# A change to a kernel

A Trainium2 kernel in raw Bass. Each change is traced through the code before it is run; then its result is given, and at the end why.

## The inputs

From the reference program:

~~~python
D_MODEL = 1024
BATCH = 1
SEQ = 512
DEPTH = 2
HEAD_DIM = 64
ROPE_THETA = 500000.0
NORM_EPS = 1e-6
Q_BLOCK = 128
A_HEADS = 4
A_Q_DIM = A_HEADS * 2 * HEAD_DIM
A_K_DIM = A_HEADS * 2 * HEAD_DIM
A_V_DIM = A_HEADS * 2 * HEAD_DIM
B_HEADS = 8
B_Q_DIM = B_HEADS * HEAD_DIM
B_KV_DIM = HEAD_DIM
IDX_HEADS = 4
IDX_DIM = 32
IDX_Q_DIM = IDX_HEADS * IDX_DIM
IDX_TOPK_MAX = 256
C_HEADS = 8
C_DIM = C_HEADS * HEAD_DIM
MOBA_BLOCK = 256
MOBA_TOPK = 3
MOBA_Q_CHUNK = 64
N_BRANCH = 3
BRANCH_WIDTH = 512
GATE_DIM = N_BRANCH * D_MODEL
IN_SPLIT = (A_Q_DIM, A_K_DIM, A_V_DIM,
            B_Q_DIM, B_KV_DIM, B_KV_DIM, IDX_Q_DIM, IDX_DIM, IDX_HEADS,
            C_DIM, C_DIM, C_DIM,
            GATE_DIM)
D_IN = (A_Q_DIM + A_K_DIM + A_V_DIM + B_Q_DIM + 2 * B_KV_DIM + IDX_Q_DIM + IDX_DIM
        + IDX_HEADS + 3 * C_DIM + GATE_DIM)
D_FF = -(-8 * D_MODEL // (3 * 256)) * 256
kernel_name = "hybrid_diff_dsa_moba_gated_block"
_drawn_inputs = setup_inputs
def setup_inputs(seed: int = 0) -> dict:
    key = jax.random.key(seed)
    ks = jax.random.split(key, 14)
    f32 = jnp.float32
    x = jax.random.normal(ks[0], (BATCH, SEQ, D_MODEL), f32)
    offset = jax.random.randint(ks[1], (BATCH, 1), 0, 1024, dtype=jnp.int32)
    positions = (offset + jnp.arange(SEQ, dtype=jnp.int32)[None, :]).astype(jnp.int32)
    w_in = jax.random.normal(ks[2], (DEPTH, D_MODEL, D_IN), f32) * D_MODEL ** -0.5
    w_branch = jax.random.normal(ks[3], (DEPTH, N_BRANCH, BRANCH_WIDTH, D_MODEL), f32) * BRANCH_WIDTH ** -0.5
    w_out = jax.random.normal(ks[4], (DEPTH, D_MODEL, D_MODEL), f32) * D_MODEL ** -0.5
    lambda_q1 = jax.random.normal(ks[5], (DEPTH, HEAD_DIM), f32) * 0.1
    lambda_k1 = jax.random.normal(ks[6], (DEPTH, HEAD_DIM), f32) * 0.1
    lambda_q2 = jax.random.normal(ks[7], (DEPTH, HEAD_DIM), f32) * 0.1
    lambda_k2 = jax.random.normal(ks[8], (DEPTH, HEAD_DIM), f32) * 0.1
    subln_g = 1.0 + 0.02 * jax.random.normal(ks[9], (DEPTH, 2 * HEAD_DIM), f32)
    norm_g = 1.0 + 0.02 * jax.random.normal(ks[10], (DEPTH, 4, D_MODEL), f32)
    w_ffn_in = jax.random.normal(ks[11], (DEPTH, D_MODEL, 2 * D_FF), f32) * D_MODEL ** -0.5
    w_ffn_out = jax.random.normal(ks[12], (DEPTH, D_FF, D_MODEL), f32) * D_FF ** -0.5
    return {"x": x, "positions": positions, "w_in": w_in, "w_branch": w_branch,
            "w_out": w_out, "lambda_q1": lambda_q1, "lambda_k1": lambda_k1,
            "lambda_q2": lambda_q2, "lambda_k2": lambda_k2, "subln_g": subln_g,
            "norm_g": norm_g, "w_ffn_in": w_ffn_in, "w_ffn_out": w_ffn_out}
def setup_inputs(seed=0):
    import zlib
    import numpy as np
    out = dict(_drawn_inputs(seed))
    spreads = {}
    factors = {}
    for name, (base, spread) in spreads.items():
        noise = np.random.default_rng([zlib.crc32(name.encode()), seed]).standard_normal(out[name].shape)
        drawn = base * np.exp(spread * noise) if base else spread * noise
        out[name] = __import__('jax').numpy.asarray(drawn.astype(out[name].dtype))
    for name, factor in factors.items():
        out[name] = (out[name] * factor).astype(out[name].dtype)
    return out
~~~

## The kernel

This version passes the check below. Parts that the changes do not touch are left out, as marked.

~~~python
import math
from contextlib import ExitStack
import numpy as np
import concourse.bass as bass
from concourse import mybir
from concourse.alu_op_type import AluOpType as ALU
P = 128
DEPTH, SEQ, D = 2, 512, 1024
KD = D // P
NT = SEQ // P
HD = 64
NPAIR = 4
WIDTH = 512
KW = WIDTH // P
FF = 2816
KF = FF // P
TOPK = min(256, SEQ // 4)
EPS = 1e-6
SCALE = HD ** -0.5
GCOLS = 2048
ARENA_KIB = 95
BIG = 1e30
TAKEN = -3e38
G_MISC = 0
G_QKV = (3, 15, 23)
G_GATE = (9, 17, 29)
G_BRANCH = (13, 21, 33)
G_OUT = 35
G_FIN = 39
G_FOUT = 61
NG = 72
T_MISC = 0
T_QKV = (4, 24, 36)
T_BRANCH = (16, 28, 48)
T_FIN = 56
NTILE = 100
RING = 4
GATE_BANK = 3
SRING = 3
TILES_OF = dict([(0, 2), (1, 1), (2, 1)]
# ... lines 41 to 43 left out
TILE_DONE, NACC = [], 0
# ... lines 45 to 51 left out
ACC_FIN = TILE_DONE[T_FIN][1]
assert len(TILE_DONE) == NTILE
Y_DONE = ([("tile", m // 2 + 1) if m % 2 == 0 else ("group", G_OUT + m // 2) for m in range(KD)],
          [("tile", KD // 2 + m + 1) if m < KD - 1 else ("group", NG - 1) for m in range(KD)])
NY = KD // 2 + KD - 1
X0 = 16
ROPE_AT = (11, 15, 23)
NROPE = 23
NIDX = 3
UNITS = NPAIR * NT
NU = 3 * UNITS
MAPS = 2 * UNITS
NM = 3 * MAPS
ROUNDS = TOPK // 8
WMASK = [0, 2 * P, 5 * P, 9 * P]
NBC = 2 * UNITS
C_INV64, C_SGN64, C_INV32, C_SGN32, NCONST = 0, 1, 2, 3, 4
def lam_init(layer):
    return 0.8 - 0.6 * math.exp(-0.3 * layer)
def two_pi_parts():
    left, parts = 2 * math.pi, []
    for _ in range(3):
        step = 2.0 ** (math.floor(math.log2(left)) - 7)
        parts.append(math.floor(left / step) * step)
        left -= parts[-1]
    return parts + [left]
def trunk(nc, x_in, pos_in, w_in, lam_in, subg_in, g_in, const_in, out):
    f32, f32r, bf16, i32 = mybir.dt.float32, mybir.dt.float32r, mybir.dt.bfloat16, mybir.dt.int32
    ACT = mybir.ActivationFunctionType
    X = mybir.AxisListType.X
    ctx = ExitStack()
    with ctx:
        def sb(name, shape, dt=f32):
            return ctx.enter_context(nc.sbuf_tensor(name, shape, dt))
        def sem(name):
            return ctx.enter_context(nc.semaphore(name))
        x = sb("x", [P, KD, SEQ])
        hhi = sb("hhi", [P, KD, SEQ], f32r)
        hlo = sb("hlo", [P, KD, SEQ], f32r)
# ... lines 91 to 93 left out
        cos64, sin64, cos32, sin32 = (sb(n, [P, SEQ]) for n in ("cos64", "sin64", "cos32", "sin32"))
# ... lines 95 to 123 left out
        def at(name, kib, shape, dt=f32):
            return nc.alloc_sbuf_tensor_at(name, shape, dt, offset=arena_at + kib * 1024)
# ... lines 126 to 137 left out
        yhi = at("yhi", 46, [P, KW, SEQ], f32r)
        ylo = at("ylo", 54, [P, KW, SEQ], f32r)
# ... lines 140 to 147 left out
        ps = ctx.enter_context(nc.psum_tensor("ps", [P, 8, SEQ], f32))
# ... lines 149 to 154 left out
        group_done = [sem(f"group_done{s}") for s in range(2)]
        acc_ready = sem("acc_ready")
        acc_free = [sem(f"acc_free{b}") for b in range(RING)]
# ... lines 158 to 165 left out
        ynorm_ready, yt_ready, yhi_ready, y_split = sem("ynorm_ready"), sem("yt_ready"), sem("yhi_ready"), sem("y_split")
        m_split = sem("m_split")
        act_split = sem("act_split")
        gate_ready, gate_free, sig_ready = sem("gate_ready"), sem("gate_free"), sem("sig_ready")
        def units():
            for u in range(UNITS):
                yield u, u // NT, u % NT, (u % NT + 1) * P
# ... lines 173 to 192 left out
        def _(pool):
# ... lines 194 to 205 left out
            with pool.Fori(1, DEPTH * NG // 2 + 1) as j:
                for s in range(2):
                    pool.wait_ge(whi_ready[s], j)
                    pool.tensor_tensor(wlo[s][:], raw[s][:], whi[s][:].bitcast(f32), ALU.subtract).then_inc(w_ready[s], 1)
        @block.tensor
        def _(pe):
            pe.wait_ge(consts_made, 11)
            def group_wait(l, g):
                pe.wait_ge(w_ready[g % 2], l * (NG // 2) + g // 2 + 1)
            def bank_wait(l, t):
                if t >= RING:
                    pe.wait_ge(acc_free[t % RING], l * (NTILE // RING) + t // RING)
            def product(dst, terms, rhs, ready=None):
                rhi, rlo = rhs
                n = len(terms)
                for i, (wh, wl, c) in enumerate(terms):
                    if ready is not None:
                        pe.wait_ge(h_ready, ready + (c + 1))
                    pe.matmul(dst, wh, rhi(c), start=(i == 0), stop=False)
                    pe.matmul(dst, wh, rlo(c), start=False, stop=False)
                    last = pe.matmul(dst, wl, rhi(c), start=False, stop=(i == n - 1))
                return last
            def cols(s, kk, width, c0, n):
                o = kk * width + c0
                return whi[s][:, o:o + n], wlo[s][:, o:o + n]
            h = (lambda c: hhi[:, c, :], lambda c: hlo[:, c, :])
            y = (lambda c: yhi[:, c, :], lambda c: ylo[:, c, :])
            m_ = (lambda c: mhi[:, c, :], lambda c: mlo[:, c, :])
            def feature_tiles(l, g, t, n=2, nk=KD, width=256, rhs=h, ready=None):
                group_wait(l, g)
                for i in range(n):
                    bank_wait(l, t + i)
                    last = product(ps[:, (t + i) % RING, :],
                                   [(*cols(g % 2, kk, width, i * P, P), kk) for kk in range(nk)], rhs, ready)
                    last.then_inc(group_done[g % 2] if i == n - 1 else acc_ready, 1)
            def token_tiles(l, g, t, ntile, per, width):
                group_wait(l, g)
                s = g % 2
                for i in range(ntile):
                    bank_wait(l, t + i)
                    for j in range(per):
                        tt = i * per + j
                        dst = ps[:, (t + i) % RING, j * width:(j + 1) * width]
                        for kk in range(KD):
                            hh, hl = (a[:, kk, tt * P:(tt + 1) * P] for a in (hhi, hlo))
                            wh, wl = (a[s][:, kk * 256:kk * 256 + width] for a in (whi, wlo))
                            pe.matmul(dst, hh, wh, start=(kk == 0), stop=False)
                            pe.matmul(dst, hh, wl, start=False, stop=False)
                            last = pe.matmul(dst, hl, wh, start=False, stop=(kk == KD - 1))
                    last.then_inc(group_done[s] if i == ntile - 1 else acc_ready, 1)
            def statistic(l, n, chunks=range(KD)):
                for c in chunks:
                    pe.wait_ge(sq_ready, l * 4 * KD + n * KD + c + 1)
                    if c == 0 and n % 2:
                        pe.wait_ge(y0_copied, l * 2 + n // 2 + 1)
                    pe.matmul(ps[:, 0, :], ones[:], tmp[c % 3][:], start=(c == 0), stop=(c == KD - 1)).then_inc(sq_used, 1)
            def indexer(l, i):
                pe.wait_ge(rope_ready, l * NROPE + NIDX)
                if i > 1:
                    pe.wait_ge(idx_used, l * (NT - 1) + i - 1)
                for hh in range(4):
                    r = slice(32 * hh, 32 * hh + 32)
                    mm = pe.matmul(ps[:, 4 + hh, 0:(i + 1) * P], iq[r, i * P:(i + 1) * P], ik[r, 0:(i + 1) * P],
                                   start=True, stop=True)
                mm.then_inc(idx_ready, 1)
            def logits(l, b, u, p, i, w):
                if b == 1 and i >= 1 and u < NT:
                    pe.wait_ge(mask_ready, l * (NT - 1) + i)
                for c in range(2):
                    m = 2 * u + c
                    if m >= SRING:
                        pe.wait_ge(exp_ready, l * NM + (b * MAPS + m - SRING + 1))
                    r = slice(HD * c, HD * c + HD)
                    kt = kb[r, 0:w] if b == 1 else k[r, p, 0:w]
                    bank = m % SRING
                    pe.matmul(ps[:, bank, 0:w], q[r, p, i * P:(i + 1) * P], kt, start=True, stop=False)
                    if b == 1 and i >= 1:
                        mm = pe.matmul(ps[:, bank, 0:w], identb[:], maskb[:, WMASK[i - 1]:WMASK[i]], start=False, stop=True)
                    else:
                        mm = pe.matmul(ps[:, bank, i * P:w], identb[:], causalb[:], start=False, stop=True)
                    mm.then_inc(s_ready, 1)
            def gate_half(l, b, n):
                m, half = n // 2, n % 2
                g = G_GATE[b] + m // 2
                if n % 4 == 0:
                    group_wait(l, g)
                if half == 0 and m:
                    pe.wait_ge(gate_free, l * 3 * KD + (b * KD + m))
                for kk in range(4 * half, 4 * half + 4):
                    wh, wl = cols(g % 2, kk, 256, (m % 2) * P, P)
                    dst = ps[:, GATE_BANK, :]
                    pe.matmul(dst, wh, hhi[:, kk, :], start=(kk == 0), stop=False)
                    pe.matmul(dst, wh, hlo[:, kk, :], start=False, stop=False)
                    last = pe.matmul(dst, wl, hhi[:, kk, :], start=False, stop=(kk == KD - 1))
                if half:
                    last.then_inc(group_done[g % 2] if m % 2 else gate_ready, 1)
            def pt_bank(b, u, c):
                return 4 + (u % 2 if b == 0 else c)
            def transposes(l, b, u, p, i, w):
                n = l * NU + b * UNITS + u
                if b == 0:
                    pe.wait_ge(diff_ready, l * UNITS + u + 1)
                    if u >= 2:
                        pe.wait_ge(pt0_ready, n - 1)
                else:
                    pe.wait_ge(exp_ready, l * NM + (b * MAPS + 2 * u + 2))
                    if u >= 1:
                        pe.wait_ge(pt0_ready, n)
                        pe.wait_ge(pt1_ready, l * NBC + (b - 1) * UNITS + u)
                for c in range(1 if b == 0 else 2):
                    for kb_ in range(i + 1):
                        mm = pe.transpose(ps[:, pt_bank(b, u, c), kb_ * P:(kb_ + 1) * P],
                                          prob[u % 2][:, c, kb_ * P:(kb_ + 1) * P], ident[:])
                mm.then_inc(t_ready, 1)
            def values(l, b, u, p, i, w):
                n = l * NU + b * UNITS + u
                pe.wait_ge(pt0_ready, n + 1)
                if b:
                    pe.wait_ge(pt1_ready, l * NBC + (b - 1) * UNITS + u + 1)
                if u >= 2:
                    pe.wait_ge(ytok_ready, n - 1)
                for c in range(1 if b == 0 else 2):
                    for j in range(i + 1):
                        vals = (v[:, j, p * P:(p + 1) * P], bvw[:, j, 0:HD], v[:, j, p * P + c * HD:p * P + (c + 1) * HD])[b]
                        dst = ps[:, 6 + u % 2, 0:P] if b == 0 else ps[:, 6 + u % 2, c * HD:(c + 1) * HD]
                        mm = pe.matmul(dst, pt[u % 2][:, c, j, :], vals, start=(j == 0), stop=(j == i))
                mm.then_inc(o_ready, 1)
            def attention(l, b):
                pe.wait_ge(rope_ready, l * NROPE + ROPE_AT[b])
                for bank in range(RING):
                    pe.wait_ge(acc_free[bank], l * (NTILE // RING) + T_BRANCH[b] // RING)
                every = list(units())
                for n in range(UNITS + 2):
                    if n < UNITS:
                        logits(l, b, *every[n])
                        gate_half(l, b, n)
                    if 0 <= n - 1 < UNITS:
                        transposes(l, b, *every[n - 1])
                    if 0 <= n - 2:
                        values(l, b, *every[n - 2])
            def to_features(l, b):
                for p in range(NPAIR):
                    if b == 0:
                        pe.wait_ge(ynorm_ready, l * NPAIR + p + 1)
                    else:
                        pe.wait_ge(ytok_ready, l * NU + b * UNITS + (p + 1) * NT)
                    if p >= 2:
                        pe.wait_ge(y_split, l * 3 * NPAIR + b * NPAIR + p - 1)
                    for i in range(NT):
                        mm = pe.transpose(ps[:, 4 + p % 2, i * P:(i + 1) * P], ytok[:, p * NT + i, :], ident[:])
                    mm.then_inc(yt_ready, 1)
            def branch_product(l, b):
                pe.wait_ge(y_split, l * 3 * NPAIR + (b + 1) * NPAIR)
                pe.wait_ge(gate_free, l * 3 * KD + (b + 1) * KD)
                for half in range(2):
                    feature_tiles(l, G_BRANCH[b] + half, T_BRANCH[b] + 4 * half, n=4, nk=KW, width=512, rhs=y)
            with pe.Fori(0, DEPTH) as l:
                statistic(l, 0)
                feature_tiles(l, G_MISC, T_MISC, ready=l * 2 * KD)
                feature_tiles(l, G_MISC + 1, T_MISC + 2, n=1)
                token_tiles(l, G_MISC + 2, T_MISC + 3, 1, NT, P)
                for b in range(3):
                    g, t = G_QKV[b], T_QKV[b]
                    feature_tiles(l, g, t)
                    if b == 0:
                        indexer(l, 1)
                    feature_tiles(l, g + 1, t + 2)
                    if b != 1:
                        if b == 0:
                            indexer(l, 2)
                        feature_tiles(l, g + 2, t + 4)
                        if b == 0:
                            indexer(l, 3)
                        feature_tiles(l, g + 3, t + 6)
                        token_tiles(l, g + 4, t + 8, 2, 2, 256)
                        token_tiles(l, g + 5, t + 10, 2, 2, 256)
                    attention(l, b)
                    to_features(l, b)
                    branch_product(l, b)
                for bank in range(RING):
                    pe.wait_ge(acc_free[bank], l * (NTILE // RING) + T_FIN // RING)
                pe.wait_ge(m_split, l * KD + KD)
                for g in range(4):
                    group_wait(l, G_OUT + g)
                    s = (G_OUT + g) % 2
                    for i in range(2):
                        last = product(ps[:, 2 * g + i, :], [(*cols(s, kk, 256, i * P, P), kk) for kk in range(KD)], m_)
                        last.then_inc(group_done[s] if i else y_ready, 1)
                    if g:
                        statistic(l, 1, (2 * g - 2, 2 * g - 1))
# ... lines 396 to 424 left out
                def act_static(k0):
                    return lambda kk: (ahi[:, k0 + kk, :], alo[:, k0 + kk, :])
# ... lines 427 to 441 left out
        def _(act):
# ... lines 443 to 451 left out
            def square(l, n, c, src):
                at_ = l * 4 * KD + n * KD + c
                if c >= 3:
                    act.wait_ge(sq_used, at_ - 2)
                act.activation(tmp[c % 3][:], src, ACT.Square).then_inc(sq_ready, 1)
            def deviation(l, n):
                act.wait_ge(sq_used, l * 4 * KD + (n + 1) * KD)
                act.activation(tmp[0][:], ps[:, 0, :], ACT.Sqrt, scale=1.0 / D, bias=eps[:]).then_inc(std_ready, 1)
            def pre_norm(l, n):
                for c in range(KD):
                    act.wait_ge(x_ready, l * 2 * KD + (X0 + (c + 1 if n else 0)))
                    square(l, n, c, x[:, c, :])
                deviation(l, n)
                for c in range(KD):
                    act.wait_ge(pre_ready, l * 2 * KD + (n // 2) * KD + c + 1)
                    act.activation(hhi[:, c, :], tmp[1 + c % 2][:], ACT.Copy).then_inc(hhi_ready, 1)
            def result_norm(l, n):
                for m in range(KD):
                    if n == 1 and m % 2 == 0 and m:
                        round_weights(l, G_OUT + m // 2 + 1)
                    how, count = Y_DONE[n // 2][m]
                    if how == "group":
                        act.wait_ge(group_done[count % 2], l * (NG // 2) + count // 2 + 1)
                    else:
                        act.wait_ge(y_ready, l * NY + count)
                    square(l, n, m, ps[:, m, :])
                deviation(l, n)
            def tile_wait(l, t):
                how, count = TILE_DONE[t]
                if how == "group":
                    act.wait_ge(group_done[count % 2], l * (NG // 2) + count // 2 + 1)
                else:
                    act.wait_ge(acc_ready, l * NACC + count)
            def round_weights(l, g):
                s, n = g % 2, g // 2
                act.wait_ge(raw_full[s], (l * (NG // 2) + (n + 1)) * 16)
                if n:
                    act.wait_ge(group_done[s], l * (NG // 2) + n)
                act.activation(whi[s][:], raw[s][:], ACT.Copy).then_inc(whi_ready[s], 1)
            def exponentials(l, b, u, p, i, w):
                n = l * NU + b * UNITS + u
                for c in range(2):
                    act.wait_ge(max_ready, l * NM + (b * MAPS + 2 * u + c + 1))
                    if u >= 2:
                        act.wait_ge(t_ready, n - 1)
                    act.activation(prob[u % 2][:, c, 0:w], ps[:, (2 * u + c) % SRING, 0:w], ACT.Exp,
                                   bias=negmax[:, u, c:c + 1], accum_out=esum[:, u, c:c + 1]).then_inc(exp_ready, 1)
            def keep_gate(l, b, m):
                g = G_GATE[b] + m // 2
                if m % 2:
                    act.wait_ge(group_done[g % 2], l * (NG // 2) + g // 2 + 1)
                else:
                    act.wait_ge(gate_ready, l * 3 * KD // 2 + (b * KD // 2 + m // 2 + 1))
                act.activation(gate[:, m, :], ps[:, GATE_BANK, :], ACT.Copy).then_inc(gate_free, 1)
            def copy_transposed(l, b, u, p, i, w):
                n = l * NU + b * UNITS + u
                act.wait_ge(t_ready, n + 1)
                if u >= 2:
                    act.wait_ge(o_ready, n - 1)
                bank = 4 + (u % 2 if b == 0 else 0)
                act.activation(pt[u % 2][:, 0, 0:i + 1, :], ps[:, bank, 0:w].rearrange("p (k q) -> p k q", q=P),
                               ACT.Copy).then_inc(pt0_ready, 1)
            with act.Fori(0, DEPTH) as l:
                round_weights(l, 0)
                round_weights(l, 1)
                pre_norm(l, 0)
                round_weights(l, 2)
                round_weights(l, 3)
                tile_wait(l, T_MISC + 3)
                act.activation(bvw[:].rearrange("p t n -> p (t n)"), ps[:, (T_MISC + 3) % RING, :], ACT.Copy)\
                   .then_inc(acc_free[(T_MISC + 3) % RING], 1)
                round_weights(l, 4)
                for b in range(3):
                    g, t = G_QKV[b], T_QKV[b]
                    round_weights(l, g + 2)
                    round_weights(l, g + 3)
                    if b != 1:
                        round_weights(l, g + 4)
                        round_weights(l, g + 5)
                        for n in range(4):
                            tile_wait(l, t + 8 + n)
                            vg, hf = n // 2, n % 2
                            act.activation(v[:, 2 * hf:2 * hf + 2, vg * 256:(vg + 1) * 256],
                                           ps[:, (t + n) % RING, :].rearrange("p (t n) -> p t n", t=2), ACT.Copy)\
                               .then_inc(acc_free[(t + n) % RING], 1)
                            if hf:
                                round_weights(l, g + 6 + vg)
                    every = list(units())
                    for n in range(UNITS + 3):
                        if n < UNITS:
                            exponentials(l, b, *every[n])
                        if n % 2 and n < UNITS:
                            keep_gate(l, b, n // 2)
                        if 0 <= n - 1 < UNITS:
                            copy_transposed(l, b, *every[n - 1])
                        if n % 4 == 3 and n < UNITS:
                            round_weights(l, G_GATE[b] + n // 4 + 2)
                        if b == 0 and n >= 3:
                            u = n - 3
                            if u:
# ... lines 552 to 554 left out
                    if b == 0:
                        act.wait_ge(ysq_ready, l * UNITS + UNITS)
                        act.activation(ystd[:], ysq[:], ACT.Sqrt, scale=1.0 / (2 * HD), bias=eps[:]).then_inc(ystd_ready, 1)
                    for p in range(NPAIR):
                        act.wait_ge(yt_ready, l * 3 * NPAIR + b * NPAIR + p + 1)
                        act.activation(yhi[:, p, :], ps[:, 4 + p % 2, :], ACT.Copy).then_inc(yhi_ready, 1)
                    act.wait_ge(gate_free, l * 3 * KD + (b + 1) * KD)
                    for m in range(KD):
                        act.activation(gate[:, m, :], gate[:, m, :], ACT.Sigmoid).then_inc(sig_ready, 1)
                    round_weights(l, G_BRANCH[b] + 2)
                    round_weights(l, G_BRANCH[b] + 3)
                result_norm(l, 1)
                pre_norm(l, 2)
                round_weights(l, G_FIN + 1)
                with act.Fori(0, KF // 2) as j:
                    for i in range(2):
                        act.wait_ge(acc_ready, l * NACC + j * 2 + (ACC_FIN + i))
                        act.wait_ge(acc_free[2 * i + 1], l * (NTILE // RING) + j + T_FIN // RING)
                        act.activation(tmp[i][:], ps[:, 2 * i, :], ACT.Silu)\
                           .then_inc(acc_free[2 * i], 1)
                        s, n = (G_FIN + i) % 2, (G_FIN + i + 2) // 2
                        act.wait_ge(raw_full[s], (l * (NG // 2) + j + (n + 1)) * 16)
                        act.wait_ge(group_done[s], l * (NG // 2) + j + n)
                        act.activation(whi[s][:], raw[s][:], ACT.Copy).then_inc(whi_ready[s], 1)
                for g in range(G_FOUT + 2, NG):
                    round_weights(l, g)
                result_norm(l, 3)
        @block.vector
        def _(dve):
# ... lines 584 to 613 left out
            def tile_wait(l, t):
                dve.drain()
                how, count = TILE_DONE[t]
                if how == "group":
                    dve.wait_ge(group_done[count % 2], l * (NG // 2) + count // 2 + 1)
                else:
                    dve.wait_ge(acc_ready, l * NACC + count)
            def rotate(l, t, dst, cos, sin, mask, scale=1.0):
                src = ps[:, t % RING, :]
                tile_wait(l, t)
                dve.scalar_tensor_tensor(tmp[2][:], src, scale, cos[:], ALU.mult, ALU.mult)
                dve.stream_shuffle(tmp[1][:], src, mask).then_inc(acc_free[t % RING], 1)
                dve.drain()
                dve.scalar_tensor_tensor(tmp[1][:], tmp[1][:], scale, sin[:], ALU.mult, ALU.mult)
                dve.drain()
                dve.tensor_tensor(dst, tmp[1][:], tmp[2][:], ALU.add).then_inc(rope_ready, 1)
            def inverse_deviation(l, n):
                dve.drain()
                dve.wait_ge(std_ready, l * 4 + n + 1)
                dve.reciprocal(rs[:], tmp[0][:])
                dve.drain()
# ... lines 635 to 649 left out
            def result_norm(l, n):
                dve.drain()
                dve.wait_ge(sq_ready, l * 4 * KD + n * KD + 1)
                dve.tensor_copy(y0[:], ps[:, 0, :]).then_inc(y0_copied, 1)
                inverse_deviation(l, n)
                for c in range(KD):
                    if c >= 2:
                        dve.wait_ge(x_ready, l * 2 * KD + (X0 + (n // 2) * KD + c - 1))
                    src = y0[:] if c == 0 else ps[:, c, :]
                    dve.scalar_tensor_tensor(res[c % 2][:], src, g_cur[:, n * KD + c:n * KD + c + 1], rs[:],
                                             ALU.mult, ALU.mult)
                    dve.drain()
                    dve.tensor_tensor(x[:, c, :], x[:, c, :], res[c % 2][:], ALU.add).then_inc(x_ready, 1)
            def index_scores(l, i):
                w = (i + 1) * P
                score, term = scores[:, WMASK[i - 1]:WMASK[i]], tmp[0][:, 0:w]
                dve.drain()
                dve.wait_ge(idx_ready, l * (NT - 1) + i)
                if i == 1:
                    dve.wait_ge(acc_free[(T_MISC + 3) % RING], l * (NTILE // RING) + 1)
                for hh in range(4):
                    op = dve.tensor_scalar(term if hh else score, ps[:, 4 + hh, 0:w], 0.0, bvw[:, i, HD + hh:HD + hh + 1],
                                           ALU.max, ALU.mult)
                    if hh == 3:
                        op.then_inc(idx_used, 1)
                    dve.drain()
                    if hh:
                        dve.tensor_tensor(score, score, term, ALU.add)
                        dve.drain()
                past = scores[:, WMASK[i] - P:WMASK[i]]
                dve.tensor_tensor(past, past, causal[:], ALU.add)
            def top_k_rounds(first, n):
                for r in range(first, first + n):
                    i = 1 + r // ROUNDS
                    score = scores[:, WMASK[i - 1]:WMASK[i]]
                    dve.drain()
                    dve.max(out=top8[:], in_=score)
                    dve.drain()
                    dve.match_replace(out=score, in_to_replace=top8[:], in_values=score, imm_value=TAKEN)
                    if r % ROUNDS == ROUNDS - 1:
                        dve.drain()
                        dve.tensor_scalar(maskb[:, WMASK[i - 1]:WMASK[i]], score, TAKEN / 2, -BIG, ALU.is_gt, ALU.mult)\
                           .then_inc(mask_ready, 1)
            def maxima(l, b, u, p, i, w):
                for c in range(2):
                    dve.drain()
                    m = 2 * u + c
                    dve.wait_ge(s_ready, l * NM + (b * MAPS + m + 1))
                    dve.tensor_reduce(negmax[:, u, c:c + 1], ps[:, m % SRING, 0:w], axis=X, op=ALU.max, negate=True)\
                       .then_inc(max_ready, 1)
            def after_exp(l, b, u, p, i, w):
                dve.drain()
                dve.wait_ge(exp_ready, l * NM + (b * MAPS + 2 * u + 2))
                dve.reciprocal(rinv[:, u, :], esum[:, u, :])
                if b == 0:
                    pr = prob[u % 2]
                    dve.drain()
                    dve.tensor_tensor(rinv[:, u, 1:2], rinv[:, u, 1:2], neglam[:], ALU.mult)
                    dve.tensor_scalar(pr[:, 0, 0:w], pr[:, 0, 0:w], rinv[:, u, 0:1], None, ALU.mult)
                    dve.drain()
                    dve.scalar_tensor_tensor(pr[:, 0, 0:w], pr[:, 1, 0:w], rinv[:, u, 1:2], pr[:, 0, 0:w],
                                             ALU.mult, ALU.add).then_inc(diff_ready, 1)
            def copy_transposed(l, b, u, p, i, w):
                n = l * NU + b * UNITS + u
                dve.wait_ge(t_ready, n + 1)
                if u >= 2:
                    dve.wait_ge(o_ready, n - 1)
                dve.tensor_copy(pt[u % 2][:, 1, 0:i + 1, :], ps[:, 5, 0:w].rearrange("p (k q) -> p k q", q=P)).then_inc(pt1_ready, 1)
# ... lines 718 to 724 left out
                        op = dve.tensor_scalar(ytok[:, u, c * HD:(c + 1) * HD], o[:, c * HD:(c + 1) * HD],
                                               rinv[:, u, c:c + 1], None, ALU.mult)
                op.then_inc(ytok_ready, 1)
            with dve.Fori(0, DEPTH) as l:
                dve.drain()
                dve.tensor_copy(g_cur[:], g_all[:, bass.ds(l, 1), :].rearrange("p a n -> p (a n)"))
                dve.tensor_copy(subg[:], subg_all[:, bass.ds(l, 1), :].rearrange("p a n -> p (a n)"))
# ... lines 732 to 734 left out
                rotate(l, T_MISC, kb[:], cos64, sin64, swap[64])
                rotate(l, T_MISC + 1, ik[:], cos32, sin32, swap[32])
                rotate(l, T_MISC + 2, iq[:], cos32, sin32, swap[32])
                for b in range(3):
                    t = T_QKV[b]
                    for i in range(4):
                        rotate(l, t + i, q[:, i, :], cos64, sin64, swap[64], SCALE)
                        if b == 0 and i in (1, 3):
                            index_scores(l, (i + 1) // 2)
                    if b != 1:
                        for i in range(4):
                            rotate(l, t + 4 + i, k[:, i, :], cos64, sin64, swap[64])
                            if b == 0 and i == 1:
                                index_scores(l, 3)
                    if b == 0:
                        top_k_rounds(0, 20)
                    every = list(units())
                    for n in range(UNITS + 2):
                        if 1 <= n <= UNITS:
                            after_exp(l, b, *every[n - 1])
                        if n < UNITS:
# ... lines 756 to 767 left out
                            op = dve.scalar_tensor_tensor(ytok[:, u, :], ytok[:, u, :], yrs[:, u:u + 1], subg[:], ALU.mult, ALU.mult)
                            if i == NT - 1:
                                op.then_inc(ynorm_ready, 1)
                    for p in range(NPAIR):
                        dve.wait_ge(yhi_ready, l * 3 * NPAIR + b * NPAIR + p + 1)
                        dve.tensor_tensor(ylo[:, p, :], ps[:, 4 + p % 2, :], yhi[:, p, :].bitcast(f32), ALU.subtract).then_inc(y_split, 1)
                    for m in range(KD):
                        t = T_BRANCH[b] + m
                        tile_wait(l, t)
                        dve.wait_ge(sig_ready, l * 3 * KD + (b * KD + m + 1))
                        dst = merged[:, m, :] if b == 0 else tmp[1][:]
                        dve.tensor_tensor(dst, ps[:, t % RING, :], gate[:, m, :], ALU.mult)\
                           .then_inc(acc_free[t % RING], 1)
                        if b:
                            dve.drain()
                            dve.tensor_tensor(merged[:, m, :], merged[:, m, :], tmp[1][:], ALU.add)
                        if b == 2:
                            dve.drain()
                            dve.tensor_copy(mhi[:, m, :], merged[:, m, :])
                            dve.drain()
                            dve.tensor_tensor(mlo[:, m, :], merged[:, m, :], mhi[:, m, :].bitcast(f32), ALU.subtract).then_inc(m_split, 1)
                result_norm(l, 1)
                pre_norm(l, 2)
                with dve.Fori(0, KF // 2) as j:
                    for i in range(2):
# ... lines 793 to 800 left out
                        dve.drain()
                        dve.tensor_tensor(al, tmp[2][:], ah.bitcast(f32), ALU.subtract).then_inc(act_split, 1)
                result_norm(l, 3)
def groups(a, width):
    kk = GCOLS // width
    kdim, n = a.shape
    a = a.reshape(kdim // (P * kk), kk, P, n // width, width)
    return a.transpose(3, 0, 2, 1, 4).reshape(-1, P, GCOLS)
def weight_stream(w_in, w_branch, w_out, w_ffn_in, w_ffn_out):
    stream = []
    for layer in range(DEPTH):
# ... lines 812 to 815 left out
        misc = [bk, bk, ik, ik, ik, ik, iq, iq] + ([bv] + [iw] * 16) * 2
        stream.append(groups(np.concatenate(misc, axis=1), 256))
        qkv = ([aq, ak, av], [bq], [cq, ck, cv])
        for b in range(3):
            stream.append(groups(np.concatenate(qkv[b], axis=1), 256))
            stream.append(groups(w[:, cut[-1] + b * D:cut[-1] + (b + 1) * D], 256))
            stream.append(groups(w_branch[layer, b], 512))
        stream.append(groups(w_out[layer], 256))
        fin = w_ffn_in[layer].reshape(D, 2, KF, P).transpose(0, 2, 1, 3).reshape(D, 2 * FF)
        stream += [groups(fin, 256), groups(w_ffn_out[layer], D)]
    return np.ascontiguousarray(np.concatenate(stream))
def constants():
    c = np.zeros((P, NCONST), np.float32)
    for n, inv, sgn in ((64, C_INV64, C_SGN64), (32, C_INV32, C_SGN32)):
        rot = n // 4
        freq = np.power(np.float32(500000.0), -np.arange(rot // 2, dtype=np.float32) * np.float32(2.0) / np.float32(rot))
        for p in range(P):
            if p % n < rot:
                c[p, inv] = freq[p % n % (rot // 2)]
                c[p, sgn] = -1.0 if p % n < rot // 2 else 1.0
    return c
def kernel(x, positions, w_in, w_branch, w_out, lambda_q1, lambda_k1, lambda_q2, lambda_k2, subln_g, norm_g,
# ... lines 838 to 853 left out
    args = [nc.dram_tensor(n, a.shape, mybir.dt.from_np(a.dtype), kind="ExternalInput").ap() for n, a in arrays.items()]
    out = nc.dram_tensor("out", (P, KD, SEQ), mybir.dt.float32, kind="ExternalOutput").ap()
# ... lines 856 to 860 left out
~~~

## The check

Each version is built for the chip and then run in the instruction-level simulator with its race detector on. The run must end, and the outputs must be finite and agree with the reference within bounds. A version can fail by a data race, a semaphore race, a deadlock, NaN or inf, wrong values, a read of memory that it has not written, or a refusal by the build. The simulator fills memory that was never written with NaN and refuses most reads of bytes that still belong to an earlier tile.

## Change 1, to the kernel above

~~~diff
--- before.py
+++ after.py
@@ -22,16 +22,17 @@
 BIG = 1e30
 TAKEN = -3e38
 G_MISC = 0
-G_QKV = (3, 15, 23)
+G_QKV = (3, 13, 21)
 G_GATE = (9, 17, 29)
-G_BRANCH = (13, 21, 33)
+G_BRANCH = (15, 27, 33)
 G_OUT = 35
 G_FIN = 39
 G_FOUT = 61
 NG = 72
 T_MISC = 0
-T_QKV = (4, 24, 36)
-T_BRANCH = (16, 28, 48)
+T_QKV = (4, 16, 28)
+T_BRANCH = (20, 40, 48)
+T_ATTENTION = (16, 28, 48)
 T_FIN = 56
 NTILE = 100
 RING = 4
@@ -65,6 +66,8 @@
 ROUNDS = TOPK // 8
 WMASK = [0, 2 * P, 5 * P, 9 * P]
 NBC = 2 * UNITS
+ITERATIONS = UNITS + 2
+GATE_STEPS = [KD * KD * n // ITERATIONS for n in range(ITERATIONS + 1)]
 C_INV64, C_SGN64, C_INV32, C_SGN32, NCONST = 0, 1, 2, 3, 4
 def lam_init(layer):
     return 0.8 - 0.6 * math.exp(-0.3 * layer)
@@ -215,15 +218,15 @@
             def bank_wait(l, t):
                 if t >= RING:
                     pe.wait_ge(acc_free[t % RING], l * (NTILE // RING) + t // RING)
-            def product(dst, terms, rhs, ready=None):
+            def product(dst, terms, rhs, ready=None, first=True, final=True):
                 rhi, rlo = rhs
                 n = len(terms)
                 for i, (wh, wl, c) in enumerate(terms):
                     if ready is not None:
                         pe.wait_ge(h_ready, ready + (c + 1))
-                    pe.matmul(dst, wh, rhi(c), start=(i == 0), stop=False)
+                    pe.matmul(dst, wh, rhi(c), start=(first and i == 0), stop=False)
                     pe.matmul(dst, wh, rlo(c), start=False, stop=False)
-                    last = pe.matmul(dst, wl, rhi(c), start=False, stop=(i == n - 1))
+                    last = pe.matmul(dst, wl, rhi(c), start=False, stop=(final and i == n - 1))
                 return last
             def cols(s, kk, width, c0, n):
                 o = kk * width + c0
@@ -231,9 +234,11 @@
             h = (lambda c: hhi[:, c, :], lambda c: hlo[:, c, :])
             y = (lambda c: yhi[:, c, :], lambda c: ylo[:, c, :])
             m_ = (lambda c: mhi[:, c, :], lambda c: mlo[:, c, :])
-            def feature_tiles(l, g, t, n=2, nk=KD, width=256, rhs=h, ready=None):
+            def feature_tiles(l, g, t, n=2, nk=KD, width=256, rhs=h, ready=None, before_tile=None):
                 group_wait(l, g)
                 for i in range(n):
+                    if before_tile:
+                        before_tile(i)
                     bank_wait(l, t + i)
                     last = product(ps[:, (t + i) % RING, :],
                                    [(*cols(g % 2, kk, width, i * P, P), kk) for kk in range(nk)], rhs, ready)
@@ -284,21 +289,18 @@
                     else:
                         mm = pe.matmul(ps[:, bank, i * P:w], identb[:], causalb[:], start=False, stop=True)
                     mm.then_inc(s_ready, 1)
-            def gate_half(l, b, n):
-                m, half = n // 2, n % 2
-                g = G_GATE[b] + m // 2
-                if n % 4 == 0:
-                    group_wait(l, g)
-                if half == 0 and m:
-                    pe.wait_ge(gate_free, l * 3 * KD + (b * KD + m))
-                for kk in range(4 * half, 4 * half + 4):
-                    wh, wl = cols(g % 2, kk, 256, (m % 2) * P, P)
-                    dst = ps[:, GATE_BANK, :]
-                    pe.matmul(dst, wh, hhi[:, kk, :], start=(kk == 0), stop=False)
-                    pe.matmul(dst, wh, hlo[:, kk, :], start=False, stop=False)
-                    last = pe.matmul(dst, wl, hhi[:, kk, :], start=False, stop=(kk == KD - 1))
-                if half:
-                    last.then_inc(group_done[g % 2] if m % 2 else gate_ready, 1)
+            def gate_steps(l, b, n):
+                for step in range(GATE_STEPS[n], GATE_STEPS[n + 1]):
+                    m, kk = step // KD, step % KD
+                    g = G_GATE[b] + m // 2
+                    if kk == 0 and m % 2 == 0:
+                        group_wait(l, g)
+                    if kk == 0 and m:
+                        pe.wait_ge(gate_free, l * 3 * KD + (b * KD + m))
+                    last = product(ps[:, GATE_BANK, :], [(*cols(g % 2, kk, 256, (m % 2) * P, P), kk)], h,
+                                   first=kk == 0, final=kk == KD - 1)
+                    if kk == KD - 1:
+                        last.then_inc(group_done[g % 2] if m % 2 else gate_ready, 1)
             def pt_bank(b, u, c):
                 return 4 + (u % 2 if b == 0 else c)
             def transposes(l, b, u, p, i, w):
@@ -333,18 +335,18 @@
             def attention(l, b):
                 pe.wait_ge(rope_ready, l * NROPE + ROPE_AT[b])
                 for bank in range(RING):
-                    pe.wait_ge(acc_free[bank], l * (NTILE // RING) + T_BRANCH[b] // RING)
+                    pe.wait_ge(acc_free[bank], l * (NTILE // RING) + T_ATTENTION[b] // RING)
                 every = list(units())
-                for n in range(UNITS + 2):
+                for n in range(ITERATIONS):
                     if n < UNITS:
                         logits(l, b, *every[n])
-                        gate_half(l, b, n)
+                    gate_steps(l, b, n)
                     if 0 <= n - 1 < UNITS:
                         transposes(l, b, *every[n - 1])
                     if 0 <= n - 2:
                         values(l, b, *every[n - 2])
-            def to_features(l, b):
-                for p in range(NPAIR):
+            def to_features(l, b, pairs):
+                for p in pairs:
                     if b == 0:
                         pe.wait_ge(ynorm_ready, l * NPAIR + p + 1)
                     else:
@@ -356,31 +358,36 @@
                     mm.then_inc(yt_ready, 1)
             def branch_product(l, b):
                 pe.wait_ge(y_split, l * 3 * NPAIR + (b + 1) * NPAIR)
-                pe.wait_ge(gate_free, l * 3 * KD + (b + 1) * KD)
                 for half in range(2):
                     feature_tiles(l, G_BRANCH[b] + half, T_BRANCH[b] + 4 * half, n=4, nk=KW, width=512, rhs=y)
+            def projections(l, b):
+                g, t = G_QKV[b], T_QKV[b]
+                feature_tiles(l, g, t)
+                if b == 0:
+                    indexer(l, 1)
+                feature_tiles(l, g + 1, t + 2, before_tile=(lambda i: to_features(l, b - 1, (2 * i, 2 * i + 1))) if b else None)
+                if b != 1:
+                    if b == 0:
+                        indexer(l, 2)
+                    feature_tiles(l, g + 2, t + 4)
+                    if b == 0:
+                        indexer(l, 3)
+                    feature_tiles(l, g + 3, t + 6)
+                    token_tiles(l, g + 4, t + 8, 2, 2, 256)
+                    token_tiles(l, g + 5, t + 10, 2, 2, 256)
             with pe.Fori(0, DEPTH) as l:
                 statistic(l, 0)
                 feature_tiles(l, G_MISC, T_MISC, ready=l * 2 * KD)
                 feature_tiles(l, G_MISC + 1, T_MISC + 2, n=1)
                 token_tiles(l, G_MISC + 2, T_MISC + 3, 1, NT, P)
+                projections(l, 0)
                 for b in range(3):
-                    g, t = G_QKV[b], T_QKV[b]
-                    feature_tiles(l, g, t)
-                    if b == 0:
-                        indexer(l, 1)
-                    feature_tiles(l, g + 1, t + 2)
-                    if b != 1:
-                        if b == 0:
-                            indexer(l, 2)
-                        feature_tiles(l, g + 2, t + 4)
-                        if b == 0:
-                            indexer(l, 3)
-                        feature_tiles(l, g + 3, t + 6)
-                        token_tiles(l, g + 4, t + 8, 2, 2, 256)
-                        token_tiles(l, g + 5, t + 10, 2, 2, 256)
                     attention(l, b)
-                    to_features(l, b)
+                    pe.wait_ge(gate_free, l * 3 * KD + (b + 1) * KD)
+                    if b < 2:
+                        projections(l, b + 1)
+                    else:
+                        to_features(l, b, range(NPAIR))
                     branch_product(l, b)
                 for bank in range(RING):
                     pe.wait_ge(acc_free[bank], l * (NTILE // RING) + T_FIN // RING)
@@ -511,6 +518,22 @@
                 bank = 4 + (u % 2 if b == 0 else 0)
                 act.activation(pt[u % 2][:, 0, 0:i + 1, :], ps[:, bank, 0:w].rearrange("p (k q) -> p k q", q=P),
                                ACT.Copy).then_inc(pt0_ready, 1)
+            def values(l, b):
+                g, t = G_QKV[b], T_QKV[b]
+                round_weights(l, g + 4)
+                round_weights(l, g + 5)
+                for n in range(4):
+                    tile_wait(l, t + 8 + n)
+                    vg, hf = n // 2, n % 2
+                    act.activation(v[:, 2 * hf:2 * hf + 2, vg * 256:(vg + 1) * 256],
+                                   ps[:, (t + n) % RING, :].rearrange("p (t n) -> p t n", t=2), ACT.Copy)\
+                       .then_inc(acc_free[(t + n) % RING], 1)
+                    if hf:
+                        round_weights(l, g + 6 + vg)
+            def high_results(l, b, pairs):
+                for p in pairs:
+                    act.wait_ge(yt_ready, l * 3 * NPAIR + b * NPAIR + p + 1)
+                    act.activation(yhi[:, p, :], ps[:, 4 + p % 2, :], ACT.Copy).then_inc(yhi_ready, 1)
             with act.Fori(0, DEPTH) as l:
                 round_weights(l, 0)
                 round_weights(l, 1)
@@ -521,31 +544,23 @@
                 act.activation(bvw[:].rearrange("p t n -> p (t n)"), ps[:, (T_MISC + 3) % RING, :], ACT.Copy)\
                    .then_inc(acc_free[(T_MISC + 3) % RING], 1)
                 round_weights(l, 4)
+                round_weights(l, G_QKV[0] + 2)
+                round_weights(l, G_QKV[0] + 3)
+                values(l, 0)
                 for b in range(3):
-                    g, t = G_QKV[b], T_QKV[b]
-                    round_weights(l, g + 2)
-                    round_weights(l, g + 3)
-                    if b != 1:
-                        round_weights(l, g + 4)
-                        round_weights(l, g + 5)
-                        for n in range(4):
-                            tile_wait(l, t + 8 + n)
-                            vg, hf = n // 2, n % 2
-                            act.activation(v[:, 2 * hf:2 * hf + 2, vg * 256:(vg + 1) * 256],
-                                           ps[:, (t + n) % RING, :].rearrange("p (t n) -> p t n", t=2), ACT.Copy)\
-                               .then_inc(acc_free[(t + n) % RING], 1)
-                            if hf:
-                                round_weights(l, g + 6 + vg)
+                    g = G_GATE[b] + 6
                     every = list(units())
                     for n in range(UNITS + 3):
                         if n < UNITS:
                             exponentials(l, b, *every[n])
-                        if n % 2 and n < UNITS:
-                            keep_gate(l, b, n // 2)
+                        for m in range(KD):
+                            if n < ITERATIONS and GATE_STEPS[n] <= m * KD + KD - 1 < GATE_STEPS[n + 1]:
+                                keep_gate(l, b, m)
                         if 0 <= n - 1 < UNITS:
                             copy_transposed(l, b, *every[n - 1])
-                        if n % 4 == 3 and n < UNITS:
-                            round_weights(l, G_GATE[b] + n // 4 + 2)
+                        for m in range(1, KD, 2):
+                            if n < ITERATIONS and GATE_STEPS[n] <= m * KD + KD - 1 < GATE_STEPS[n + 1]:
+                                round_weights(l, G_GATE[b] + m // 2 + 2)
                         if b == 0 and n >= 3:
                             u = n - 3
                             if u:
@@ -555,12 +570,17 @@
                     if b == 0:
                         act.wait_ge(ysq_ready, l * UNITS + UNITS)
                         act.activation(ystd[:], ysq[:], ACT.Sqrt, scale=1.0 / (2 * HD), bias=eps[:]).then_inc(ystd_ready, 1)
-                    for p in range(NPAIR):
-                        act.wait_ge(yt_ready, l * 3 * NPAIR + b * NPAIR + p + 1)
-                        act.activation(yhi[:, p, :], ps[:, 4 + p % 2, :], ACT.Copy).then_inc(yhi_ready, 1)
+                    high_results(l, b, (0, 1))
+                    if b < 2:
+                        round_weights(l, g)
+                    high_results(l, b, (2, 3))
                     act.wait_ge(gate_free, l * 3 * KD + (b + 1) * KD)
                     for m in range(KD):
                         act.activation(gate[:, m, :], gate[:, m, :], ACT.Sigmoid).then_inc(sig_ready, 1)
+                    if b < 2:
+                        round_weights(l, g + 1)
+                    if b == 1:
+                        values(l, 2)
                     round_weights(l, G_BRANCH[b] + 2)
                     round_weights(l, G_BRANCH[b] + 3)
                 result_norm(l, 1)
@@ -725,6 +745,22 @@
                         op = dve.tensor_scalar(ytok[:, u, c * HD:(c + 1) * HD], o[:, c * HD:(c + 1) * HD],
                                                rinv[:, u, c:c + 1], None, ALU.mult)
                 op.then_inc(ytok_ready, 1)
+            def low_results(l, b, pairs):
+                for p in pairs:
+                    dve.wait_ge(yhi_ready, l * 3 * NPAIR + b * NPAIR + p + 1)
+                    dve.tensor_tensor(ylo[:, p, :], ps[:, 4 + p % 2, :], yhi[:, p, :].bitcast(f32), ALU.subtract).then_inc(y_split, 1)
+            def projections(l, b):
+                for i in range(4):
+                    rotate(l, T_QKV[b] + i, q[:, i, :], cos64, sin64, swap[64], SCALE)
+                    if b and i in (1, 2):
+                        low_results(l, b - 1, (2 * i - 2, 2 * i - 1))
+                    if b == 0 and i in (1, 3):
+                        index_scores(l, (i + 1) // 2)
+                if b != 1:
+                    for i in range(4):
+                        rotate(l, T_QKV[b] + 4 + i, k[:, i, :], cos64, sin64, swap[64])
+                        if b == 0 and i == 1:
+                            index_scores(l, 3)
             with dve.Fori(0, DEPTH) as l:
                 dve.drain()
                 dve.tensor_copy(g_cur[:], g_all[:, bass.ds(l, 1), :].rearrange("p a n -> p (a n)"))
@@ -735,21 +771,11 @@
                 rotate(l, T_MISC, kb[:], cos64, sin64, swap[64])
                 rotate(l, T_MISC + 1, ik[:], cos32, sin32, swap[32])
                 rotate(l, T_MISC + 2, iq[:], cos32, sin32, swap[32])
+                projections(l, 0)
+                top_k_rounds(0, 20)
                 for b in range(3):
-                    t = T_QKV[b]
-                    for i in range(4):
-                        rotate(l, t + i, q[:, i, :], cos64, sin64, swap[64], SCALE)
-                        if b == 0 and i in (1, 3):
-                            index_scores(l, (i + 1) // 2)
-                    if b != 1:
-                        for i in range(4):
-                            rotate(l, t + 4 + i, k[:, i, :], cos64, sin64, swap[64])
-                            if b == 0 and i == 1:
-                                index_scores(l, 3)
-                    if b == 0:
-                        top_k_rounds(0, 20)
                     every = list(units())
-                    for n in range(UNITS + 2):
+                    for n in range(ITERATIONS):
                         if 1 <= n <= UNITS:
                             after_exp(l, b, *every[n - 1])
                         if n < UNITS:
@@ -768,9 +794,10 @@
                             op = dve.scalar_tensor_tensor(ytok[:, u, :], ytok[:, u, :], yrs[:, u:u + 1], subg[:], ALU.mult, ALU.mult)
                             if i == NT - 1:
                                 op.then_inc(ynorm_ready, 1)
-                    for p in range(NPAIR):
-                        dve.wait_ge(yhi_ready, l * 3 * NPAIR + b * NPAIR + p + 1)
-                        dve.tensor_tensor(ylo[:, p, :], ps[:, 4 + p % 2, :], yhi[:, p, :].bitcast(f32), ALU.subtract).then_inc(y_split, 1)
+                    if b < 2:
+                        projections(l, b + 1)
+                    else:
+                        low_results(l, b, range(NPAIR))
                     for m in range(KD):
                         t = T_BRANCH[b] + m
                         tile_wait(l, t)
@@ -816,9 +843,11 @@
         misc = [bk, bk, ik, ik, ik, ik, iq, iq] + ([bv] + [iw] * 16) * 2
         stream.append(groups(np.concatenate(misc, axis=1), 256))
         qkv = ([aq, ak, av], [bq], [cq, ck, cv])
+        stream.append(groups(np.concatenate(qkv[0], axis=1), 256))
         for b in range(3):
-            stream.append(groups(np.concatenate(qkv[b], axis=1), 256))
             stream.append(groups(w[:, cut[-1] + b * D:cut[-1] + (b + 1) * D], 256))
+            if b < 2:
+                stream.append(groups(np.concatenate(qkv[b + 1], axis=1), 256))
             stream.append(groups(w_branch[layer, b], 512))
         stream.append(groups(w_out[layer], 256))
         fin = w_ffn_in[layer].reshape(D, 2, KF, P).transpose(0, 2, 1, 3).reshape(D, 2 * FF)
~~~

### Trace

1. The hunks, in order.
   - Constants: `G_QKV`, `G_BRANCH`, `T_QKV` and `T_BRANCH` are renumbered. `T_ATTENTION`, `ITERATIONS` and `GATE_STEPS` are new.
   - PE helpers: `product` gains `first`/`final`, and `feature_tiles` gains `before_tile`.
   - PE: `gate_half` becomes `gate_steps` (bank 3, `gate_free`, `gate_ready`, `group_done`).
   - PE: `attention` waits on `T_ATTENTION`. `to_features` takes pairs (banks 4 and 5). The `gate_free` wait leaves `branch_product`. `projections(b+1)` runs between attention b and branch b.
   - ACT: `values` and `high_results` are factored out, and the rounding and keeping schedules are altered.
   - DVE: `low_results` and `projections` are interleaved.
   - Host: `weight_stream` is reordered.

2. Group numbering against the stream. The stream is misc 0-2, qkv0 with 6 groups (3-8), gate0 (9-12), qkv1 with 2 (13, 14), branch0 (15, 16), gate1 (17-20), qkv2 (21-26), branch1 (27, 28), gate2 (29-32), branch2 (33, 34), out 35. This equals the new tuples. Tiles are qkv0 4-15, qkv1 16-19, branch0 20-27, qkv2 28-39, branch1 40-47, branch2 48-55. That also agrees, and `T_FIN` stays 56. The lines that fill `TILES_OF` and `TILE_DONE` are left out. If they walk groups by number, the counts follow; this is not shown.

3. Does ACT round every group once and in order? Layer start: 0 to 6, then `values(l, 0)` gives 7, 8, 9, 10. Attention 0, `G_GATE[b] + m // 2 + 2` for m=1,3,5,7: 11, 12, 13, 14. Then `g` = 15, `g + 1` = 16, and `G_BRANCH[0]` + 2 and + 3 are 17, 18. Attention 1: 19-22, then 23, 24, `values(l, 2)` 25-28, then 29, 30. Attention 2: 31-34, then 35, 36. No group is skipped or doubled.

4. `GATE_STEPS` by hand: 0, 3, 7, 10, 14, 17, 21, 24, 28, 32, 35, 39, 42, 46, 49, 53, 56, 60, 64. In iteration 2 the steps are 7, 8, 9: m=0 ends and m=1 begins, so PE waits `gate_free` inside iteration 2. Can this lock? ACT iteration 2 keeps m=0 after exp(2). Exp(2) needs max(2), whose logits PE issued before `gate_steps`, and `t_ready` 1, from PE iteration 1. ACT's iteration-1 tail, `copy_transposed(0)`, also needs only PE iteration 1. PE is therefore released.

5. Middle and last trips. Iteration 8 has steps 28-31, so m=3 ends and ACT then rounds group 12. Step 48, the first of m=6, comes in iteration 14 (46-48), long after. For m=4 (step 32, iteration 9), group 11 was rounded after m=1 (step 15, iteration 4). Iteration 17 has steps 60-63: m=7 ends, ACT with n=17 below 18 keeps it and rounds 14. PE there has no logits left, and `values(15)` follows the gate; ACT's `copy_transposed(15)` was at n=16. No cycle appears. DVE lines for the tail of its loop are partly left out; the shown `after_exp` and `maxima` fit.

6. Accumulation of the split gate product. With one term, `start=(first and i == 0)` is true only at kk=0, and `stop` only at kk=7. No other group uses bank 3 meanwhile, so the `has_written` bits persist between steps, and the sum is the old one.

7. Are banks 0-3 free when `projections(b+1)` starts? Tile 16 writes bank 0 after `values(15)`. PE's last `transposes` waited `diff_ready` (b=0) or `exp_ready` for all 32 maps (b=1), so every exp read of banks 0-2 is over. Bank 3 is covered by `pe.wait_ge(gate_free, l * 3 * KD + (b + 1) * KD)`, placed before the projections. `bank_wait` for tile 16 asks 4 frees, which tiles 0-15 gave.

8. The interleaving at b=1. PE: group 13 (tiles 16, 17), pairs 0 and 1, tile 18, pairs 2 and 3, tile 19. DVE: rotate 16, 17, `low_results` 0 and 1, rotate 18, `low_results` 2 and 3, rotate 19. ACT: `high_results` 0 and 1, round 15 (needs group 13 done, already earlier on PE), `high_results` 2 and 3. Pair 2 waits `y_split` at b offset 0 for p - 1 = 1, given by DVE before rotate 18. The three sequences meet without a cycle. The branch index passed is `b - 1` inside `projections` and the loop's own `b` in ACT's `high_results`, so `yt_ready`, `yhi_ready` and `y_split` keep their counts.

9. Banks 4 and 5 at pair 0: for b=0 `ynorm_ready` follows all of attention 0. For b=1 the last `values` waited `pt0_ready` and `pt1_ready`, so the transposed copies have been read. Later, attention's transposes rewrite these banks only after `branch_product` waited for all four `y_split`.

10. ACT at b=1 after the sigmoids: round 24 needs group 22 (tiles 30, 31 and the pairs), whose `high_results` already ran. Round 25 needs group 23, rounded before pairs 2 and 3 were copied. Tiles 36-39 use banks 0-3, and `(t + n) % RING` with t=28 gives 0-3. Rounds 27 and 28 follow groups 25 and 26. Round 29 waits for group 27, the first half of branch1; DVE frees its tiles with `sig_ready` already posted. This closes.

11. Attention after a branch: `T_ATTENTION` is 16, 28, 48, so 4, 7 and 12 frees per bank. Before attention 1, tiles 0-27 make seven each; before attention 2, tiles 0-47 make twelve. ACT and DVE both increment `acc_free`, but each tile's write waits for its bank's prior free, so counts cannot be met by the wrong increment.

12. Overwrites moved earlier. `q` for b+1 is written after `tile_wait` on tile 16, behind attention's matmuls; PE matmuls complete in program order, as the Trainium skill's TensorE page states. `v` is rewritten when attention 1, which reads `bvw`, is the last one finished. `k` likewise. `gate` is kept for b+1 only after attention's `acc_free` wait, which follows DVE's gate reads. `yhi` is rewritten after PE's later transposes, behind the branch matmuls.

13. Does `yhi`/`ylo` (46-62 KiB of the arena) share bytes with `q`, `k` or `v`? Now y of branch b stays live while these are written. Those allocation lines are left out, so it cannot be settled. The printed code shows no overlap.

14. DVE hazards: `rotate` begins with `tile_wait`, which drains; `low_results` reads PSUM and `yhi`, behind `yhi_ready`; the merge also drains first. `tmp[1]` and `tmp[2]` have no ACT user between `pre_norm(l, 0)` and `result_norm(l, 1)` in the printed lines. `ROPE_AT` 15 and 23 match 3+8+4 and +8.

15. Forecast: a pass is expected. The riskiest new access is the projection tiles writing banks 0-3 straight after attention, closed by the last `transposes` waits and the moved `gate_free` wait. The remaining risk lies in the unseen arena layout and `TILE_DONE` construction.

Verdict before the run: it passes the check (chance of passing: 84 in 100).

### Result

The version passed the check.

## Why change 1 passed

A near version failed with a data race:

~~~text
RaceCondition: Single-core race (core 0)
READ(raw1) without proper synchronization with prior op WRITE(raw1) that updates raw_full1 to 224, but this READ only waited on raw_full1 >= 208. The prior op is SDMA packets on HWDGE queue of SP (qSPDynamicHW) engines 0,1,2,3,4,5,6,7,8,9,10,11,12,13,14,15 (#33 on engine 0).
Prior Instruction I-105 :  SP DMACopy out=[dt.float32@raw1_set:[[2048, 128], [1, 2048]], R64[SP_bcreg0_lo:SP_bcreg0_hi]] in=[dt.float32@w_in_set:R[SP_tmp_103][[2048, 128], [1, 2048]], R64[SP_bcreg0_lo:SP_bcreg0_hi]] queue=qSPDynamicHW mode=Copy oob_is_err=True cce_op=AluOpType.bypass single_packet=False ant_dge_precooked=True  update:S[raw_full1]+=16
[cut]
~~~

From that version to this one:

~~~diff
--- before.py
+++ after.py
@@ -581,6 +581,4 @@
                         round_weights(l, g + 1)
                     if b == 1:
-                        round_weights(l, g + 2)
-                        round_weights(l, g + 3)
                         values(l, 2)
                     round_weights(l, G_BRANCH[b] + 2)
@@ -778,5 +776,5 @@
                 for b in range(3):
                     every = list(units())
-                    for n in range(UNITS + 2):
+                    for n in range(ITERATIONS):
                         if 1 <= n <= UNITS:
                             after_exp(l, b, *every[n - 1])
~~~

The easiest place to break is the rounding order on ACT. Each `round_weights(l, g)` waits for exactly one load: `act.wait_ge(raw_full[s], (l * (NG // 2) + (n + 1)) * 16)`. Every group must therefore be rounded once and in order. At `b == 1`, `g = G_GATE[b] + 6` is 23, so the printed calls round 23 and 24. `values(l, 2)` then rounds 25 and 26 itself (`g + 4`, `g + 5` with `G_QKV[2]` = 21), and 27 and 28 after them.

The near version also called `round_weights(l, g + 2)` and `round_weights(l, g + 3)` before `values(l, 2)`, so 25 and 26 were rounded twice. Group 25 has s = 1 and n = 12, and in layer 0 its wait is 13 × 16 = 208, already met at the second call. The next load into `raw1` is group 27, which brings `raw_full1` to 14 × 16 = 224. The message gives exactly these numbers. It does not name the reader, so the second rounding of group 25 is the likely one.

The rule is that a read and a write of the same buffer that can meet must be ordered: either the read is held behind the write's completion (here its count), or the write is held behind the read. Deleting the two calls restores one rounding per load. The other hunk changes nothing: `ITERATIONS = UNITS + 2`.

On a chip. No chip run of this version is shown, and a pass in the simulator leaves that open.

The trace in hindsight. Step 3 decided it: it lists 23, 24, then 25-28 from `values(l, 2)` and finds "No group is skipped or doubled", the property the near version lacked. Step 15 ranked the PSUM tiles as the riskiest access instead, though the near run broke on `raw1`.

Step 5 is false in "Step 48, the first of m=6, comes in iteration 14 (46-48)". `GATE_STEPS[13]` is 46 and `GATE_STEPS[14]` is 49, so it is iteration 13; group 12, rounded in iteration 8, is still early enough.

Steps 2 and 13 rested on left-out lines, the filling of `TILE_DONE` and the arena layout. The pass shows no fault from either in the simulator.

To carry over. When a repeated block is factored into a helper and calls are moved around it, list every weight group each path rounds and check that none appears twice, because a second rounding's wait is already met and cannot order it after the next load.
